# A change to a kernel

A Trainium2 kernel in raw Bass. Each change is traced through the code before it is run; then its result is given, and at the end why.

## The inputs

From the reference program:

~~~python
D_MODEL = 1024
BATCH = 1
SEQ = 256
DEPTH = 1
N_BRANCH = 4
BRANCH_W = D_MODEL // 4
POOL_WINDOWS = (2, 4, 8, 16)
POOL_GROUPS = len(POOL_WINDOWS)
POOL_GW = BRANCH_W // POOL_GROUPS
SG_HEADS = 4
SG_CHUNK = 128
SG_HD = BRANCH_W // SG_HEADS
CONV_WIDTH = 31
ATT_HEADS = 4
ATT_HD = BRANCH_W // ATT_HEADS
ATT_BLOCK = 128
COL_SIZES = (
    BRANCH_W,
    2 * BRANCH_W,
    2 * BRANCH_W,
    BRANCH_W,
    BRANCH_W,
    BRANCH_W,
    ATT_HEADS,
    N_BRANCH * D_MODEL,
)
COL_TOTAL = int(sum(COL_SIZES))
COL_SPLITS = tuple(int(i) for i in np.cumsum(COL_SIZES)[:-1])
N_EXPERTS = 64
TOP_K = 6
N_GROUPS = 8
TOPK_GROUPS = 4
EXPERT_FF = 256
SHARED_FF = 256
ROUTE_SCALE = 2.5
MOE_CHUNK = 128
EPS = 1e-6
N_MOD = 6
kernel_name = "hybrid_pool_sgmlp_conformer_fox_moe_adaln"
_drawn_inputs = setup_inputs
def setup_inputs(seed: int = 0) -> dict:
    key = jax.random.key(seed)
    ks = jax.random.split(key, 32)
    f32 = jnp.float32
    n = lambda i, shape: jax.random.normal(ks[i], shape, dtype=f32)
    L, D, E = DEPTH, D_MODEL, N_EXPERTS
    return {
        "x": n(0, (BATCH, SEQ, D)),
        "c": n(1, (BATCH, D)),
        "w_in": n(2, (L, D, COL_TOTAL)) * D ** -0.5,
        "b_f": 3.0 + 0.5 * n(3, (L, ATT_HEADS)),
        "pool_w": n(4, (L, POOL_GROUPS, POOL_GW, POOL_GW)) * POOL_GW ** -0.5,
        "pool_scale": 1.0 + 0.1 * n(5, (L, BRANCH_W)),
        "sg_ln_g": 1.0 + 0.1 * n(6, (L, BRANCH_W)),
        "sg_ln_b": 0.02 * n(7, (L, BRANCH_W)),
        "sg_w": n(8, (L, SG_HEADS, SG_CHUNK, SG_CHUNK)) * (0.5 * SG_CHUNK ** -0.5),
        "sg_b": 1.0 + 0.1 * n(9, (L, SG_HEADS, SG_CHUNK)),
        "conv_w": n(10, (L, CONV_WIDTH, BRANCH_W)) * CONV_WIDTH ** -0.5,
        "conv_b": 0.02 * n(11, (L, BRANCH_W)),
        "conv_ln_g": 1.0 + 0.1 * n(12, (L, BRANCH_W)),
        "conv_ln_b": 0.02 * n(13, (L, BRANCH_W)),
        "w_branch": n(14, (L, N_BRANCH, BRANCH_W, D)) * BRANCH_W ** -0.5,
        "w_out": n(15, (L, D, D)) * D ** -0.5,
        "mix_norm_g": 1.0 + 0.1 * n(16, (L, D)),
        "ffn_norm_g": 1.0 + 0.1 * n(17, (L, D)),
        "ada_w": n(18, (L, D, N_MOD * D)) * (0.5 * D ** -0.5),
        "ada_b": 0.02 * n(19, (L, N_MOD * D)),
        "router_w": n(20, (L, D, E)) * D ** -0.5,
        "router_bias": 0.01 * n(21, (L, E)),
        "exp_w1": n(22, (L, E, D, EXPERT_FF)) * D ** -0.5,
        "exp_w3": n(23, (L, E, D, EXPERT_FF)) * D ** -0.5,
        "exp_w2": n(24, (L, E, EXPERT_FF, D)) * EXPERT_FF ** -0.5,
        "shared_w1": n(25, (L, D, SHARED_FF)) * D ** -0.5,
        "shared_w3": n(26, (L, D, SHARED_FF)) * D ** -0.5,
        "shared_w2": n(27, (L, SHARED_FF, D)) * SHARED_FF ** -0.5,
        "final_norm_g": 1.0 + 0.1 * n(28, (D,)),
    }
def setup_inputs(seed=0):
    import zlib
    import numpy as np
    out = dict(_drawn_inputs(seed))
    spreads = {}
    factors = {'sg_ln_g': 3.095, 'sg_ln_b': 26.535, 'conv_b': 3.527, 'conv_ln_b': 3.761}
    for name, (base, spread) in spreads.items():
        noise = np.random.default_rng([zlib.crc32(name.encode()), seed]).standard_normal(out[name].shape)
        drawn = base * np.exp(spread * noise) if base else spread * noise
        out[name] = __import__('jax').numpy.asarray(drawn.astype(out[name].dtype))
    for name, factor in factors.items():
        out[name] = (out[name] * factor).astype(out[name].dtype)
    return out
~~~

## The kernel

This version passes the check below. Parts that the changes do not touch are left out, as marked.

~~~python
from contextlib import ExitStack
import concourse.bass as bass
from concourse import mybir
F32 = mybir.dt.float32
I32 = mybir.dt.int32
F32R = mybir.dt.float32r
ALU = mybir.AluOpType
ACT = mybir.ActivationFunctionType
AX = mybir.AxisListType.X
P = 128
D = 1024
T = 256
TB = T // P
KD = D // P
BW = 256
NB = 4
HEADS = 4
HD = BW // HEADS
TAPS = 31
E = 64
TOPK = 6
GROUPS = 8
TOPG = 4
ROUTE_SCALE = 2.5
FF = 256
CAP = 32
PAIRS = E // 2
MAX_PASS = P // CAP
EPS = 1e-6
NEG = -1e30
COL = {"pool": 0, "sg_u": 256, "sg_v": 512, "conv_a": 768, "conv_g": 1024, "q": 1280, "k": 1536,
       "v": 1792, "f": 2048, "gate": 2052}
RING_PAIRS = 2
SLOTS = 6 * RING_PAIRS
STEPS = PAIRS // RING_PAIRS
GROUP = 4
BODY_PAIRS = 2 * GROUP
BODIES = PAIRS // BODY_PAIRS
BODY_STEPS = BODY_PAIRS // RING_PAIRS
SPLIT = BODIES // 2
SPARE_PAIR = BODY_PAIRS - 1
SPAN = GROUP * P
UNIT = 2048
LOW, HIGH = slice(0, UNIT // 2), slice(UNIT // 2, UNIT)
MIX = ["conv_g", "conv_a", "q", "k", "v", "sg_v", "sg_u", "pool"]
CONV_AT = 4
LAG = 3
FIRST_READS = 6
AHEAD = 2
N_GATE = 16
N_EARLY = 8
ADA_AT = [0, 2, 1, 3, 4, 5, 8, 9, 6, 7, 10, 11]
CONV_FIRST = 15
def unit_plan():
    units = [("ada", i) for i in range(8)] + [("mix", i) for i in range(8)]
    for g in range(N_GATE):
        if g % 4 == 3:
            units.append(("branch", g // 4))
        units += [("gate", g), ("ada", 8 + g)]
    units += [("out", i) for i in range(4)] + [("sw1", 0), ("sw3", 0)]
    return units
UNITS = unit_plan()
SHIFT = -len(UNITS) % SLOTS
SLOT = {u: (i + SHIFT) % SLOTS for i, u in enumerate(UNITS)}
LAST = {SLOT[u]: u for u in UNITS}
BEFORE = {u: UNITS[i - SLOTS] for i, u in enumerate(UNITS) if i >= SLOTS}
FILLS = {u: i // SLOTS for i, u in enumerate(UNITS)}
CONST = {"ident": 128, "upper": 128, "strict": 128, "ones": 256,
         "fold": 64, "fold_f": HEADS, "inv": 512, "iota": CAP, "thr": 3, "mask": 384}
C_AT, C_W = {}, 0
# ... lines 71 to 73 left out
C_EARLY = C_AT["upper"]
PARAM = {"c": 8, "mix_g": 8, "shift_b": 8, "scale_b": 8, "pool_scale": 2, "conv_b": 2, "conv_g": 2, "conv_beta": 2,
         "conv_w": 2 * TAPS, "b_f": 1}
P_AT, P_W = {}, 0
# ... lines 78 to 80 left out
MISC = {"wf": KD * 32, "sg_w": HEADS * P, "pool_w": 2 * P, "sg_g": BW, "sg_beta": BW, "sg_bias": 2 * T}
M_AT, M_W = {}, 0
# ... lines 83 to 85 left out
OUT_BANK = [6, 7, 4, 5]
def decoder_layer(nc, a, out):
    with ExitStack() as ctx:
        def sb(name, shape, dt=F32):
            return ctx.enter_context(nc.sbuf_tensor(name, shape, dt))
        def sem(name):
            return ctx.enter_context(nc.semaphore(name))
# ... lines 93 to 111 left out
        x_sb = sb("x_sb", [P, TB, D])
        h2_hT = sb("h2_hT", [P, 4 * D])
        hT = h2_hT[:, 2 * D:].rearrange("p (k t) -> p k t", k=KD)
# ... lines 115 to 128 left out
        def mi(name, pattern, **kw):
            return misc[:, M_AT[name]:M_AT[name] + MISC[name]].rearrange(pattern, **kw)
# ... lines 131 to 136 left out
        PAD = TAPS - 1
        PP = 16
        KA = HD + 2
        reg2 = h2_hT[:, 0:2 * D]
        part = reg2[:, :].rearrange("p (i n) -> p i n", i=4)
        scale_b = reg2[:, 0:D]
# ... lines 143 to 152 left out
        with ExitStack() as mixing:
            def early(name, shape):
                return mixing.enter_context(nc.sbuf_tensor(name, shape, F32))
# ... lines 156 to 181 left out
            par = early("par", [P, P_W])
            crep = early("crep", [P, KD, 32])
            csig = early("csig", [P, KD])
            cact = early("cact", [P, KD])
            ada_c = early("ada_c", [P, 4, 4])
            a_c = early("a_c", [P, KD])
            s_c = early("s_c", [P, KD])
# ... lines 189 to 201 left out
        def gathered_at(parity, m, k):
            return xg[:, k // 2, k % 2 * GROUP + m, :] if parity else xg[:, m, k % 2 * GROUP + k // 2, :]
        def gathered_row(parity, k):
            return xg[:, k // 2, k % 2 * GROUP:(k % 2 + 1) * GROUP, :] if parity else xg[:, :, k % 2 * GROUP + k // 2, :]
# ... lines 206 to 220 left out
        sg1, th, hid = ch(FF), ch(FF), ch(FF)
        bank = [ctx.enter_context(nc.psum_tensor(f"bank{i}", [P, 512], F32)) for i in range(8)]
        B_UNIT = [0, 1]
        B_UNIT_0 = [0, 4]
        B_CAST = [3, 3, 3, 3, 3, 3, 3, 2]
        B_OUT = [0, 1, 2, 3]
        B_GATH, B_HID, B_Y = 4, 5, [6, 7]
        B_FIRST = [6, 3]
        B_SCORE = [0, 1]
        B_SHARED = [7, 4]
        landed = [sem(f"landed{s}") for s in range(SLOTS)]
# ... lines 232 to 236 left out
        w13_used = [sem(f"w13_used{r}") for r in range(RING_PAIRS)]
        w2_used = [sem(f"w2_used{r}") for r in range(RING_PAIRS)]
        names = """x_in const_in par_in misc_in late_in bias_in v_step a_step p_step
            final_in c_sig c_rep x_sq x_var x_rstd xn_done xT_done ada_done ada_read col_done acc_step ac_done h_done
            unit_done g_top f_half f_tiled f_done f_read exp_f cum_done cum_rows  conv_done
            q_done k_done tv_done sigv_done v_var v_rstd vn_done tu_done sigu_done
            sgw_done sg_done sg_y pooled_done pool_mm pool_y zero_done
            csum_done conv_c cvar_done conv_var conv_rstd conv_n conv_sig conv_y
# ... lines 245 to 250 left out
        S = {n: sem(n) for n in names}
        unit_read = [sem(f"unit_read{b}") for b in range(2)]
        def cn(name, lo=0, hi=None):
            at = C_AT[name]
            return const[:, at + lo:at + (CONST[name] if hi is None else hi)]
        def pr(name, lo=0, hi=None):
            at = P_AT[name]
            return par[:, at + lo:at + (PARAM[name] if hi is None else hi)]
        ident = cn("ident")
        def unit(u):
            return ring[:, SLOT[u], :]
        def linker(eng, s):
            count = [0]
            def link(ins):
                count[0] += 1
                ins.then_inc(s, 1)
                eng.wait_ge(s, count[0])
            return link
        def source(u):
            kind, i = u
            if kind == "ada":
                c = ADA_AT[i // 2] * 512
                return a["ada_w"][0, (i % 2) * 512:(i % 2 + 1) * 512, c:c + 512].rearrange("(k p) n -> p k n", p=P)
            if kind in ("mix", "gate"):
                c = COL[MIX[i]] if kind == "mix" else COL["gate"] + (i % 4) * D + (i // 4) * 256
                return a["w_in"][0, :, c:c + 256].rearrange("(k p) n -> p k n", p=P)
            if kind == "branch":
                return a["w_branch"][0, :, :, i * 256:(i + 1) * 256].rearrange("n (j p) d -> p (n j) d", p=P)
            if kind == "out":
                return a["w_out"][0, i * 256:(i + 1) * 256, :].rearrange("(j p) d -> p j d", p=P)
            return a["shared_" + kind[1:]][0].rearrange("(p k) f -> p (k f)", k=KD)
        def used_up(u):
            kind, i = u
            return {"ada": (S["ada_done"], i + 1) if i < N_EARLY else (S["acc_done"], i - N_EARLY + 1), "mix": (S["unit_done"], i + 1), "gate": (S["unit_done"], 9 + i),
                    "branch": (S["branch_done"], 4 * i + 4), "out": (S["out_mm"], 4), "sw1": (S["sh_done"], TB),
                    "sw3": (S["sh_done"], TB)}[kind]
        w13_src = [a[n][0].rearrange("e (p k) f -> e p (k f)", k=KD) for n in ("exp_w1", "exp_w3")]
# ... lines 288 to 290 left out
        def _(sp):
            sp.dma_start(x_sb[:, :, :], a["x"][0].rearrange("(b p) d -> p b d", p=P)).then_inc(S["x_in"], 16)
            for u in UNITS:
                if u in BEFORE:
# ... lines 295 to 300 left out
            def load_13(r, e, w, it, cols=slice(0, UNIT)):
                sp.dma_start(ring[:, 6 * r + 2 * e + w, cols],
                             w13_src[w][bass.ds(it * (2 * RING_PAIRS) + (2 * r + e), 1), :, cols].rearrange("e p n -> (e p) n"))\
                  .then_inc(w13_low[r] if cols == LOW else w13_landed[r], 16)
# ... lines 305 to 327 left out
            def load_spare_half(j):
                sp.wait_ge(*[(S["picked_done"], TB), (S["pair_gates"], 1)][j])
                sp.dma_start(spare_half[j], w2_src[2 * SPARE_PAIR][:, j * D:(j + 1) * D]).then_inc(spare_landed, 16)
# ... lines 331 to 366 left out
        def _(pool):
            link = linker(pool, S["p_step"])
            link(pool.memset(glu[:, :, 0:PAD], 0.0))
            def fill(t, value, count):
                pool.memset(t, value).then_inc(S["zero_done"], 1)
                pool.wait_ge(S["zero_done"], count)
            fill(zp[:, :, 0:PP], 0.0, 1)
            pool.wait_ge(S["ada_done"], N_EARLY)
            pool.dma_start(misc, a["misc"]).then_inc(S["misc_in"], 16)
            pool.dma_start(const[:, C_EARLY:], a["const"][:, C_EARLY:]).then_inc(S["misc_in"], 16)
            pool.dma_start(router[:, :, :], a["router_w"][0].rearrange("(p k) e -> p k e", k=KD)).then_inc(S["late_in"], 16)
            pool.dma_start(r_bias[:, :], a["router_bias"][0:1, :].partition_broadcast(P)).then_inc(S["late_in"], 16)
            fill(w2s[:, :, 0:PP], 0.0, 2)
            fill(w4s[:, :, 0:PP], 0.0, 3)
            fill(w8s[:, 0:PP], 0.0, 4)
            pool.wait_ge(S["xT_done"], 2 * KD)
            fill(qa[HD:KA, :, :], 1.0, 5)
            fill(ka[HD:KA, :, :], 1.0, 6)
            pool.wait_ge(S["sg_y"], 1)
            pool.wait_ge(S["pool_mm"], 1)
            pool.dma_start(shared_w2, a["shared_w2"][0].rearrange("(p j) d -> p (j d)", j=2)).then_inc(S["sw2_in"], 16)
            pool.wait_ge(S["pT_done"], HEADS)
            pool.wait_ge(S["av_done"], 1)
            for dst, v in ((gate_m, 2), (scale_b, 4), (shift_f, 3), (gate_f, 5)):
                pool.dma_start(dst, a["ada_bp"][0:1, v * D:(v + 1) * D].partition_broadcast(P)).then_inc(S["bias_in"], 16)
            pool.dma_start(scale_f, a["ffn_norm_g"][0:1, :].partition_broadcast(P)).then_inc(S["bias_in"], 16)
            pool.wait_ge(S["final_in"], 16)
            pool.wait_ge(S["last_scaled"], 1)
            pool.tensor_tensor(h2[:, 0, 512:D], h2[:, 0, 512:D], final_g[:, 512:D], ALU.mult).then_inc(S["last_done"], 1)
        @block.scalar
        def _(act):
# ... lines 398 to 400 left out
            act.wait_ge(S["par_in"], 16)
            act.activation(csig[:, :], pr("c"), ACT.Sigmoid).then_inc(S["c_sig"], 1)
            act.wait_ge(S["x_in"], 16)
            for tb in range(TB):
                link(act.activation(junk[:, :], x_sb[:, tb, :], ACT.Square, accum_out=ssq[:, tb:tb + 1]))
            act.activation(ssq[:, 2:4], ssq[:, 0:2], ACT.Copy, scale=1.0 / D).then_inc(S["x_sq"], 1)
            act.wait_ge(S["x_var"], 1)
            act.activation(rstd[:, 2:4], rstd[:, 0:2], ACT.Sqrt).then_inc(S["x_rstd"], 1)
            for i in range(4):
                act.wait_ge(S["ada_done"], 2 * i + 2)
                act.activation(part[:, i, :], bank[i][:, :], ACT.Copy).then_inc(S["ada_read"], 1)
                if i % 2:
                    act.wait_ge(S["xT_done"], 2 * KD)
                    act.wait_ge(S["ac_done"], i + 1)
                    for k in (2 * i, 2 * i + 1):
                        act.activation(hT[:, k, :], bank[4 + k // 2][:, (k % 2) * 256:(k % 2 + 1) * 256], ACT.Identity,
                                       bias=s_c[:, k:k + 1], scale=a_c[:, k:k + 1]).then_inc(S["h_done"], 1)
            def read_unit(i):
                act.wait_ge(S["unit_done"], i + 1)
            def ub(i):
                return bank[B_UNIT[i % 2]]
            read_unit(0)
            act.activation(sig_c[:, 0, :], bank[B_UNIT_0[0]][:, 0:T], ACT.Sigmoid).then_inc(S["g_top"], 1)
            act.activation(sig_c[:, 1, :], bank[B_UNIT_0[1]][:, 0:T], ACT.Sigmoid).then_inc(unit_read[0], 1)
            read_unit(2)
            act.wait_ge(S["f_half"], 1)
            act.activation(f_tiles[:, :], bank[7][:, 0:T], ACT.Copy).then_inc(S["f_tiled"], 1)
            act.wait_ge(S["zero_done"], 6)
            for h in range(HEADS):
                lo = 64 * (h % 2)
                ins = act.activation(qa[0:HD, h, :], ub(2)[lo:lo + HD, (h // 2) * T:(h // 2 + 1) * T], ACT.Copy,
                                     scale=HD ** -0.5)
                ins.then_inc(unit_read[0] if h == HEADS - 1 else S["q_done"], 1)
            act.wait_ge(S["f_read"], 2)
            link(act.activation(fz[:, 2, :], fz[:, 1, :], ACT.Exp, scale=-1.0))
            act.activation(fz[:, 1, :], fz[:, 2, :], ACT.Ln, bias=1.0).then_inc(S["exp_f"], 1)
            read_unit(3)
            for h in range(HEADS):
                lo = 64 * (h % 2)
                ins = act.activation(ka[0:HD, h, :], ub(3)[lo:lo + HD, (h // 2) * T:(h // 2 + 1) * T], ACT.Copy)
                ins.then_inc(unit_read[1] if h == HEADS - 1 else S["k_done"], 1)
            act.wait_ge(S["cum_done"], 2)
            act.dma_start(qa[HD:HD + 1, :, :], fz[:, 0:1, :]).then_inc(S["cum_rows"], 16)
            act.dma_start(ka[HD + 1:HD + 2, :, :], fz[:, 1:2, :]).then_inc(S["cum_rows"], 16)
            read_unit(4)
            act.activation(v_sb[:, :, :].rearrange("p b c -> p (b c)"), ub(4)[:, :], ACT.Copy)\
               .then_inc(unit_read[0], 1)
            def exps(h):
                act.wait_ge(S["logit_done"], 3 * (h + 1))
                for qb in range(2):
                    lo, n = (0, P) if qb == 0 else (P, T)
                    act.activation(prob[:, h, lo:lo + n], logit[:, h % 2, lo:lo + n], ACT.Exp,
                                   bias=nmax[:, h, qb:qb + 1], accum_out=psum_p[:, h, qb:qb + 1])\
                       .then_inc(S["exp_done"], 1)
            def probs_turned(h):
                act.wait_ge(S["pT_done"], h + 1)
                act.activation(probT[:, h, :], bank[4 + h][:, 0:384], ACT.Copy).then_inc(S["pT_read"], 1)
            exps(0)
            exps(1)
            read_unit(5)
            act.activation(zv[:, :, :].rearrange("p b c -> p (b c)"), ub(5)[:, :], ACT.Copy)\
               .then_inc(unit_read[1], 1)
            exps(2)
            exps(3)
            read_unit(6)
            act.activation(zu[:, :, :].rearrange("p b c -> p (b c)"), ub(6)[:, :], ACT.Copy)\
               .then_inc(unit_read[0], 1)
            probs_turned(0)
            probs_turned(1)
# ... lines 470 to 472 left out
            act.wait_ge(S["tv_done"], 1)
            act.activation(tv[:, :, :], tv[:, :, :], ACT.Sigmoid).then_inc(S["sigv_done"], 1)
            act.wait_ge(S["tu_done"], 1)
            act.activation(tu[:, :, :], tu[:, :, :], ACT.Sigmoid).then_inc(S["sigu_done"], 1)
            probs_turned(2)
            probs_turned(3)
            act.wait_ge(S["v_var"], 1)
            act.activation(rstd[:, 14:16], rstd[:, 12:14], ACT.Sqrt).then_inc(S["v_rstd"], 1)
            act.wait_ge(S["av_done"], 1)
            act.activation(y[:, 3, :, :].rearrange("p j t -> p (j t)"), bank[4][:, :], ACT.Copy).then_inc(S["av_y"], 1)
            for g in range(N_GATE):
                read_unit(8 + g)
                if g >= LAG + 2:
                    act.wait_ge(S["gb_done"], g - LAG - 1)
                act.activation(sig[:, g % (LAG + 2), :], ub(g)[:, :], ACT.Sigmoid).then_inc(unit_read[g % 2], 1)
                if g == CONV_AT:
                    act.wait_ge(S["conv_var"], 1)
                    act.activation(mean_c[:, :], rs_c[:, :], ACT.Sqrt).then_inc(S["conv_rstd"], 1)
                    act.wait_ge(S["conv_n"], 2)
                    act.activation(sq_c[:, :, :], conv[:, :, :], ACT.Sigmoid).then_inc(S["conv_sig"], 1)
            def square_2(k):
                cols = slice((k % 2) * 512, (k % 2 + 1) * 512)
# ... lines 495 to 497 left out
            def root_2(tb):
                act.wait_ge(S["x2_var"], tb + 1)
                act.activation(rstd[:, 6 + tb:7 + tb], rstd[:, 4 + tb:5 + tb], ACT.Sqrt).then_inc(S["x2_rstd"], 1)
# ... lines 501 to 506 left out
            def leading(tb):
                act.activation(h_part[0][:, tb, :, :], h2[:, tb, :].rearrange("p (q k) -> p k q", k=KD), ACT.Copy)\
                   .then_inc(S["part_done"], 1)
            def score_halves(tb):
                act.wait_ge(S["sc_half"], tb + 1)
                act.activation(sc_T[:, tb, 0:P], bank[B_SCORE[tb]][:, 0:P], ACT.Copy).then_inc(S["sc_read"], 1)
            def scores(tb):
                act.wait_ge(S["sc_mm"], tb + 1)
                act.activation(score[:, tb, :], bank[B_SCORE[tb]][:, P:P + E], ACT.Sigmoid).then_inc(S["score_done"], 1)
# ... lines 516 to 529 left out
            def shared_sigmoid(tb):
                act.wait_ge(S["sh_done"], tb + 1)
                act.activation(hid_s[:, tb, :], bank[B_SHARED[tb]][:, 0:FF], ACT.Sigmoid).then_inc(S["sh_sig"], 1)
# ... lines 533 to 582 left out
        def _(dve):
            link = linker(dve, S["v_step"])
            dve.wait_ge(S["c_sig"], 1)
            link(dve.tensor_tensor(cact[:, :], csig[:, :], pr("c"), ALU.mult))
            dve.tensor_copy(crep[:, :, :], cact[:, :].unsqueeze(2).to_broadcast([P, KD, 32])).then_inc(S["c_rep"], 1)
            dve.wait_ge(S["x_sq"], 1)
            link(dve.tensor_scalar(rstd[:, 0:2], ssq[:, 2:4], EPS, None, ALU.add))
            dve.reciprocal(rstd[:, 0:2], rstd[:, 0:2]).then_inc(S["x_var"], 1)
            dve.wait_ge(S["x_rstd"], 1)
            for tb in range(TB):
                dve.tensor_scalar(xn[:, tb, :], x_sb[:, tb, :], rstd[:, 2 + tb:3 + tb], None, ALU.mult)\
                   .then_inc(S["xn_done"], 1)
            for i in range(4):
                dve.wait_ge(S["col_done"], i + 1)
                at = slice(4 * (i // 2), 4 * (i // 2) + 4)
                link(dve.tensor_reduce(ada_c[:, i, :], bank[i][:, :].rearrange("p (c q r) -> p c q r", c=4, q=4)[:, :, :, 0],
                                       AX, ALU.add))
                if i % 2 == 0:
                    dve.tensor_tensor(s_c[:, at], ada_c[:, i, :], pr("shift_b")[:, at], ALU.add).then_inc(S["ac_done"], 1)
                else:
                    link(dve.tensor_tensor(ada_c[:, i, :], ada_c[:, i, :], pr("scale_b")[:, at], ALU.add))
                    dve.scalar_tensor_tensor(out=a_c[:, at], in0=ada_c[:, i, :], scalar=1.0, in1=pr("mix_g")[:, at],
                                             op0=ALU.add, op1=ALU.mult).then_inc(S["ac_done"], 1)
                    dve.wait_ge(S["ac_done"], i + 1)
                    dve.wait_ge(S["xT_done"], 2 * KD)
                    for k in (2 * i - 2, 2 * i - 1):
                        dve.tensor_scalar(hT[:, k, :], bank[4 + k // 2][:, (k % 2) * 256:(k % 2 + 1) * 256], a_c[:, k:k + 1],
                                          s_c[:, k:k + 1], ALU.mult, ALU.add).then_inc(S["h_done"], 1)
            dve.wait_ge(S["misc_in"], 32)
            for h in range(HEADS):
                dve.tensor_tensor(sgw[:, h, :], sgw[:, h, :], cn("upper"), ALU.mult).then_inc(S["sgw_done"], 1)
            dve.wait_ge(S["unit_done"], 2)
            dve.wait_ge(S["g_top"], 1)
            dve.wait_ge(unit_read[0], 1)
            dve.wait_ge(S["p_step"], 1)
            dve.tensor_tensor(glu[:, :, PAD:PAD + T], bank[1][:, :].rearrange("p (j t) -> p j t", j=2),
                              sig_c[:, :, :], ALU.mult).then_inc(unit_read[1], 1)
            dve.wait_ge(S["f_done"], 1)
            dve.tensor_scalar(fz[:, 0, :], bank[7][0:HEADS, T:2 * T], par[0:HEADS, P_AT["b_f"]:P_AT["b_f"] + 1], None,
                              ALU.add).then_inc(S["f_read"], 1)
            dve.wait_ge(S["f_read"], 1)
            dve.scalar_tensor_tensor(out=fz[:, 1, :], in0=fz[:, 0, :], scalar=-1.0, in1=fz[:, 0, :],
# ... lines 625 to 631 left out
            dve.tensor_scalar(fz[:, 1, :], fz[:, 0, :], -1.0, None, ALU.mult).then_inc(S["cum_done"], 1)
# ... lines 633 to 662 left out
                dve.sem_inc(S["acc_done"], 1)
# ... lines 664 to 752 left out
                dve.tensor_tensor(o, bank[4 + g % 2][:, :], sig[:, g % (LAG + 2), :], ALU.mult).then_inc(S["gb_done"], 1)
# ... lines 754 to 970 left out
        def _(pe):
            def mm(o, lhsT, rhs, start=True, stop=True):
                return pe.matmul(o, lhsT, rhs, start=start, stop=stop, skip_group_check=True)
            def ready(u):
                pe.wait_ge(landed[SLOT[u]], 16 * (FILLS[u] + 1))
            pe.wait_ge(S["const_in"], 16)
            def ada(i):
                u = ("ada", i)
                ready(u)
                w = unit(u).rearrange("p (k n) -> p k n", k=4)
                for q in range(4):
                    ins = mm(bank[i // 2][32 * q:32 * q + 32, :], crep[:, 4 * (i % 2) + q, :], w[:, q, :], i % 2 == 0, i % 2 == 1)
                ins.then_inc(S["ada_done"], 1)
            def columns(i):
                pe.wait_ge(S["ada_read"], i + 1)
                for c in range(4):
                    ins = pe.transpose(bank[i][:, c * P:(c + 1) * P], part[:, i, c * P:(c + 1) * P], ident)
                ins.then_inc(S["col_done"], 1)
            def keep_busy(count):
                pe.wait_ge(S["ac_done"], 1)
                for i in range(count):
                    mm(bank[0][:, 256:512], ident, x_sb[:, 0, 0:256])
            pe.wait_ge(S["c_rep"], 1)
            for i in range(3):
                ada(i)
            for tb in range(TB):
                pe.wait_ge(S["xn_done"], tb + 1)
                for k in range(KD):
                    pe.transpose(bank[4 + k // 2][:, (k % 2) * T + tb * P:(k % 2) * T + (tb + 1) * P],
                                 xn[:, tb, k * P:(k + 1) * P], ident).then_inc(S["xT_done"], 1)
            columns(0)
            ada(3)
            ada(4)
            columns(1)
            ada(5)
            keep_busy(1)
            columns(2)
            ada(6)
            keep_busy(3)
            ada(7)
            keep_busy(1)
            columns(3)
            keep_busy(1)
            def begin_unit(i, u):
                ready(u)
                if i >= 2:
                    pe.wait_ge(unit_read[i % 2], i // 2)
                return bank[B_UNIT[i % 2]], unit(u).rearrange("p (k n) -> p k n", k=KD)
            def forget_sum():
                pe.wait_ge(S["f_tiled"], 1)
                mm(bank[7][0:HEADS, T:2 * T], cn("fold_f"), f_tiles[:, :]).then_inc(S["f_done"], 1)
            def channels(i, u, between=None):
                b, w = begin_unit(i, u)
                for m in range(2):
                    if m and between:
                        between()
                    for k in range(KD):
                        ins = mm(b[:, m * T:(m + 1) * T], w[:, k, m * P:(m + 1) * P], hT[:, k, :], k == 0, k == KD - 1)
                ins.then_inc(S["unit_done"], 1)
            def tokens(i, u):
                b, w = begin_unit(i, u)
                for tb in range(TB):
                    for k in range(KD):
                        ins = mm(b[:, tb * BW:(tb + 1) * BW], hT[:, k, tb * P:(tb + 1) * P], w[:, k, :], k == 0, k == KD - 1)
                ins.then_inc(S["unit_done"], 1)
            def logits(h):
                b = bank[4 + h]
                mm(b[:, 0:P], qa[:, h, 0:P], ka[:, h, 0:P])
                mm(b[:, P:P + T], qa[:, h, P:T], ka[:, h, :]).then_inc(S["logits_done"], 1)
            def turn_probs(h):
                pe.wait_ge(S["prob_done"], 2 * h + 2)
                for q in range(3):
                    ins = pe.transpose(bank[4 + h][:, q * P:(q + 1) * P], prob[:, h, q * P:(q + 1) * P], ident)
                ins.then_inc(S["pT_done"], 1)
            pe.wait_ge(S["h_done"], KD // 2)
            w = begin_unit(0, ("mix", 0))[1]
            for half in range(2):
                if half:
                    pe.wait_ge(S["h_done"], KD)
                for m in range(2):
                    for k in range(half * (KD // 2), (half + 1) * (KD // 2)):
                        ins = mm(bank[B_UNIT_0[m]][:, 0:T], w[:, k, m * P:(m + 1) * P], hT[:, k, :], k == 0, k == KD - 1)
            ins.then_inc(S["unit_done"], 1)
            channels(1, ("mix", 1))
            channels(2, ("mix", 2))
            pe.wait_ge(S["misc_in"], 32)
            for k in range(KD):
                ins = mm(bank[7][32 * (k % 4):32 * (k % 4) + 32, 0:T], wf[:, k, :], hT[:, k, :], k < 4, k >= 4)
            ins.then_inc(S["f_half"], 1)
            channels(3, ("mix", 3), forget_sum)
            tokens(4, ("mix", 4))
            pe.wait_ge(unit_read[0], 2)
            pe.wait_ge(unit_read[1], 2)
            pe.wait_ge(S["cum_rows"], 32)
            for h in range(HEADS):
                logits(h)
            tokens(5, ("mix", 5))
            channels(6, ("mix", 6))
            turn_probs(0)
            turn_probs(1)
            channels(7, ("mix", 7))
            turn_probs(2)
            turn_probs(3)
            def attend():
                pe.wait_ge(unit_read[0], 3)
                for h in range(HEADS):
                    pe.wait_ge(S["pT_read"], HEADS if h == 0 else h + 1)
                    lo, c = 64 * (h % 2), (h // 2) * T
                    vh = slice(h * HD, (h + 1) * HD)
                    mm(bank[4][lo:lo + HD, c:c + P], v_sb[:, 0, vh], probT[:, h, 0:P])
                    mm(bank[4][lo:lo + HD, c + P:c + T], v_sb[:, 0, vh], probT[:, h, P:T], True, False)
                    ins = mm(bank[4][lo:lo + HD, c + P:c + T], v_sb[:, 1, vh], probT[:, h, T:T + P], False, True)
                ins.then_inc(S["av_done"], 1)
            def spatial():
                pe.wait_ge(S["vn_done"], TB)
                pe.wait_ge(S["sgw_done"], HEADS)
                for h in range(HEADS):
                    lo, c = 64 * (h % 2), (h // 2) * T
                    for tb in range(TB):
                        ins = mm(bank[5][lo:lo + HD, c + tb * P:c + (tb + 1) * P], zv[:, tb, h * HD:(h + 1) * HD],
                                 sgw[:, h, :])
                ins.then_inc(S["sg_done"], 1)
            def pool_linear():
                pe.wait_ge(S["pooled_done"], 1)
                for j in range(2):
                    ins = mm(bank[6][:, j * T:(j + 1) * T], pool_w[:, j, :], pooled[:, j, :])
                ins.then_inc(S["pool_mm"], 1)
# ... lines 1098 to 1122 left out
            for g in range(N_GATE):
                channels(8 + g, ("gate", g))
                if g == 0:
                    attend()
                if g == 1:
                    spatial()
                    pool_linear()
                if g == CONV_AT - 1:
                    pe.wait_ge(S["conv_done"], 2 * TAPS)
                    channel_sum(bank[7], conv, S["csum_done"])
                if g == CONV_AT:
# ... lines 1134 to 1177 left out
            def route_sum(tb):
                pe.wait_ge(S["sc_read"], tb + 1)
                mm(bank[B_SCORE[tb]][:, P:P + E], sc_T[:, tb, 0:P], cn("fold")).then_inc(S["sc_mm"], 1)
# ... lines 1181 to 1374 left out
_INS = ["x", "w_in", "w_branch", "w_out", "ffn_norm_g", "ada_w", "router_w", "router_bias", "exp_w1", "exp_w3", "exp_w2",
        "shared_w1", "shared_w3", "shared_w2", "final_norm_g"]
def kernel(**inputs):
# ... lines 1378 to 1387 left out
    aps = {n[:-5]: nc.dram_tensor(n, v.shape, mybir.dt.from_np(v.dtype), kind="ExternalInput").ap()
           for n, v in arrays.items()}
    out = nc.dram_tensor("out_dram", (1, T, D), F32, kind="ExternalOutput").ap()
# ... lines 1391 to 1394 left out
~~~

## The check

Each version is built for the chip and then run in the instruction-level simulator with its race detector on. The run must end, and the outputs must be finite and agree with the reference within bounds. A version can fail by a data race, a semaphore race, a deadlock, NaN or inf, wrong values, a read of memory that it has not written, or a refusal by the build. The simulator fills memory that was never written with NaN and refuses most reads of bytes that still belong to an earlier tile.

## Change 1, to the kernel above

~~~diff
--- before.py
+++ after.py
@@ -49,10 +49,18 @@
 AHEAD = 2
 N_GATE = 16
 N_EARLY = 8
+QUARTERS = 4
+QK = KD // QUARTERS
+QUARTER_AT = 768
+QUARTER_W = 1024
+QUARTER_COLS = [256, 0, 512, 768]
 ADA_AT = [0, 2, 1, 3, 4, 5, 8, 9, 6, 7, 10, 11]
 CONV_FIRST = 15
 def unit_plan():
-    units = [("ada", i) for i in range(8)] + [("mix", i) for i in range(8)]
+    units = []
+    for q in range(QUARTERS):
+        units += [("ada", 2 * q), ("ada", 2 * q + 1), ("quarter", q)]
+    units += [("mix", i) for i in range(4, 8)]
     for g in range(N_GATE):
         if g % 4 == 3:
             units.append(("branch", g // 4))
@@ -182,6 +190,7 @@
             par = early("par", [P, P_W])
             crep = early("crep", [P, KD, 32])
             csig = early("csig", [P, KD])
+            one_c = early("one_c", [P, 1])
             cact = early("cact", [P, KD])
             ada_c = early("ada_c", [P, 4, 4])
             a_c = early("a_c", [P, KD])
@@ -221,7 +230,7 @@
         sg1, th, hid = ch(FF), ch(FF), ch(FF)
         bank = [ctx.enter_context(nc.psum_tensor(f"bank{i}", [P, 512], F32)) for i in range(8)]
         B_UNIT = [0, 1]
-        B_UNIT_0 = [0, 4]
+        B_COLS = [3, 4, 5, 6]
         B_CAST = [3, 3, 3, 3, 3, 3, 3, 2]
         B_OUT = [0, 1, 2, 3]
         B_GATH, B_HID, B_Y = 4, 5, [6, 7]
@@ -237,8 +246,8 @@
         w13_used = [sem(f"w13_used{r}") for r in range(RING_PAIRS)]
         w2_used = [sem(f"w2_used{r}") for r in range(RING_PAIRS)]
         names = """x_in const_in par_in misc_in late_in bias_in v_step a_step p_step
-            final_in c_sig c_rep x_sq x_var x_rstd xn_done xT_done ada_done ada_read col_done acc_step ac_done h_done
-            unit_done g_top f_half f_tiled f_done f_read exp_f cum_done cum_rows  conv_done
+            final_in c_sig c_rep x_sq x_var x_rstd xn_done xT_done ada_done ada_read col_done early_step early_done quarter_done acc_step ac_done h_done
+            unit_done f_half f_tiled f_done f_read exp_f cum_done cum_rows  conv_done
             q_done k_done tv_done sigv_done v_var v_rstd vn_done tu_done sigu_done
             sgw_done sg_done sg_y pooled_done pool_mm pool_y zero_done
             csum_done conv_c cvar_done conv_var conv_rstd conv_n conv_sig conv_y
@@ -257,6 +266,8 @@
             at = P_AT[name]
             return par[:, at + lo:at + (PARAM[name] if hi is None else hi)]
         ident = cn("ident")
+        def unit_bank(i):
+            return i if i < 4 else B_UNIT[i % 2]
         def unit(u):
             return ring[:, SLOT[u], :]
         def linker(eng, s):
@@ -268,6 +279,11 @@
             return link
         def source(u):
             kind, i = u
+            if kind == "ada" and i < N_EARLY:
+                c = (i % 2) * D + (i // 2) * 256
+                return a["ada_w"][0, :, c:c + 256].rearrange("(k p) n -> p k n", p=P)
+            if kind == "quarter":
+                return a["w_in"][0, i * QK * P:(i + 1) * QK * P, QUARTER_AT:QUARTER_AT + QUARTER_W].rearrange("(k p) n -> p k n", p=P)
             if kind == "ada":
                 c = ADA_AT[i // 2] * 512
                 return a["ada_w"][0, (i % 2) * 512:(i % 2 + 1) * 512, c:c + 512].rearrange("(k p) n -> p k n", p=P)
@@ -281,7 +297,8 @@
             return a["shared_" + kind[1:]][0].rearrange("(p k) f -> p (k f)", k=KD)
         def used_up(u):
             kind, i = u
-            return {"ada": (S["ada_done"], i + 1) if i < N_EARLY else (S["acc_done"], i - N_EARLY + 1), "mix": (S["unit_done"], i + 1), "gate": (S["unit_done"], 9 + i),
+            return {"ada": (S["ada_done"], i + 1) if i < 2 else (S["early_done"], i - 1) if i < N_EARLY else (S["acc_done"], i - N_EARLY + 1),
+                    "quarter": (S["quarter_done"], i + 1) if i < QUARTERS - 1 else (S["unit_done"], 4), "mix": (S["unit_done"], i + 1), "gate": (S["unit_done"], 9 + i),
                     "branch": (S["branch_done"], 4 * i + 4), "out": (S["out_mm"], 4), "sw1": (S["sh_done"], TB),
                     "sw3": (S["sh_done"], TB)}[kind]
         w13_src = [a[n][0].rearrange("e (p k) f -> e p (k f)", k=KD) for n in ("exp_w1", "exp_w3")]
@@ -367,11 +384,12 @@
         def _(pool):
             link = linker(pool, S["p_step"])
             link(pool.memset(glu[:, :, 0:PAD], 0.0))
+            link(pool.memset(one_c[:, :], 1.0))
             def fill(t, value, count):
                 pool.memset(t, value).then_inc(S["zero_done"], 1)
                 pool.wait_ge(S["zero_done"], count)
             fill(zp[:, :, 0:PP], 0.0, 1)
-            pool.wait_ge(S["ada_done"], N_EARLY)
+            pool.wait_ge(S["early_done"], N_EARLY - 2)
             pool.dma_start(misc, a["misc"]).then_inc(S["misc_in"], 16)
             pool.dma_start(const[:, C_EARLY:], a["const"][:, C_EARLY:]).then_inc(S["misc_in"], 16)
             pool.dma_start(router[:, :, :], a["router_w"][0].rearrange("(p k) e -> p k e", k=KD)).then_inc(S["late_in"], 16)
@@ -406,22 +424,20 @@
             act.activation(ssq[:, 2:4], ssq[:, 0:2], ACT.Copy, scale=1.0 / D).then_inc(S["x_sq"], 1)
             act.wait_ge(S["x_var"], 1)
             act.activation(rstd[:, 2:4], rstd[:, 0:2], ACT.Sqrt).then_inc(S["x_rstd"], 1)
-            for i in range(4):
-                act.wait_ge(S["ada_done"], 2 * i + 2)
-                act.activation(part[:, i, :], bank[i][:, :], ACT.Copy).then_inc(S["ada_read"], 1)
-                if i % 2:
-                    act.wait_ge(S["xT_done"], 2 * KD)
-                    act.wait_ge(S["ac_done"], i + 1)
-                    for k in (2 * i, 2 * i + 1):
-                        act.activation(hT[:, k, :], bank[4 + k // 2][:, (k % 2) * 256:(k % 2 + 1) * 256], ACT.Identity,
-                                       bias=s_c[:, k:k + 1], scale=a_c[:, k:k + 1]).then_inc(S["h_done"], 1)
+            act.wait_ge(S["ada_done"], 2)
+            act.activation(part[:, 0, :], bank[B_COLS[0]][:, :], ACT.Copy).then_inc(S["ada_read"], 1)
+            for q in range(QUARTERS):
+                k = QK * q + 1
+                act.wait_ge(S["xT_done"], 2 * QK * (q + 1))
+                act.wait_ge(S["ac_done"], 2 * (q + 1))
+                act.activation(hT[:, k, :], bank[4 + q][:, T:2 * T], ACT.Identity,
+                               bias=s_c[:, k:k + 1], scale=a_c[:, k:k + 1]).then_inc(S["h_done"], 1)
             def read_unit(i):
                 act.wait_ge(S["unit_done"], i + 1)
             def ub(i):
-                return bank[B_UNIT[i % 2]]
+                return bank[unit_bank(i)]
             read_unit(0)
-            act.activation(sig_c[:, 0, :], bank[B_UNIT_0[0]][:, 0:T], ACT.Sigmoid).then_inc(S["g_top"], 1)
-            act.activation(sig_c[:, 1, :], bank[B_UNIT_0[1]][:, 0:T], ACT.Sigmoid).then_inc(unit_read[0], 1)
+            act.activation(sig_c[:, :, :].rearrange("p j t -> p (j t)"), ub(0)[:, :], ACT.Sigmoid).then_inc(unit_read[0], 1)
             read_unit(2)
             act.wait_ge(S["f_half"], 1)
             act.activation(f_tiles[:, :], bank[7][:, 0:T], ACT.Copy).then_inc(S["f_tiled"], 1)
@@ -435,6 +451,7 @@
             link(act.activation(fz[:, 2, :], fz[:, 1, :], ACT.Exp, scale=-1.0))
             act.activation(fz[:, 1, :], fz[:, 2, :], ACT.Ln, bias=1.0).then_inc(S["exp_f"], 1)
             read_unit(3)
+            act.wait_ge(unit_read[1], 1)
             for h in range(HEADS):
                 lo = 64 * (h % 2)
                 ins = act.activation(ka[0:HD, h, :], ub(3)[lo:lo + HD, (h // 2) * T:(h // 2 + 1) * T], ACT.Copy)
@@ -455,11 +472,11 @@
             def probs_turned(h):
                 act.wait_ge(S["pT_done"], h + 1)
                 act.activation(probT[:, h, :], bank[4 + h][:, 0:384], ACT.Copy).then_inc(S["pT_read"], 1)
-            exps(0)
-            exps(1)
             read_unit(5)
             act.activation(zv[:, :, :].rearrange("p b c -> p (b c)"), ub(5)[:, :], ACT.Copy)\
                .then_inc(unit_read[1], 1)
+            exps(0)
+            exps(1)
             exps(2)
             exps(3)
             read_unit(6)
@@ -478,13 +495,17 @@
             probs_turned(3)
             act.wait_ge(S["v_var"], 1)
             act.activation(rstd[:, 14:16], rstd[:, 12:14], ACT.Sqrt).then_inc(S["v_rstd"], 1)
+            def gate_read(g):
+                read_unit(8 + g)
+                if g >= LAG + 2:
+                    act.wait_ge(S["gb_done"], g - LAG - 1)
+                act.activation(sig[:, g % (LAG + 2), :], ub(8 + g)[:, :], ACT.Sigmoid).then_inc(unit_read[g % 2], 1)
+            gate_read(0)
             act.wait_ge(S["av_done"], 1)
             act.activation(y[:, 3, :, :].rearrange("p j t -> p (j t)"), bank[4][:, :], ACT.Copy).then_inc(S["av_y"], 1)
             for g in range(N_GATE):
-                read_unit(8 + g)
-                if g >= LAG + 2:
-                    act.wait_ge(S["gb_done"], g - LAG - 1)
-                act.activation(sig[:, g % (LAG + 2), :], ub(g)[:, :], ACT.Sigmoid).then_inc(unit_read[g % 2], 1)
+                if g:
+                    gate_read(g)
                 if g == CONV_AT:
                     act.wait_ge(S["conv_var"], 1)
                     act.activation(mean_c[:, :], rs_c[:, :], ACT.Sqrt).then_inc(S["conv_rstd"], 1)
@@ -592,27 +613,48 @@
             for tb in range(TB):
                 dve.tensor_scalar(xn[:, tb, :], x_sb[:, tb, :], rstd[:, 2 + tb:3 + tb], None, ALU.mult)\
                    .then_inc(S["xn_done"], 1)
-            for i in range(4):
-                dve.wait_ge(S["col_done"], i + 1)
-                at = slice(4 * (i // 2), 4 * (i // 2) + 4)
-                link(dve.tensor_reduce(ada_c[:, i, :], bank[i][:, :].rearrange("p (c q r) -> p c q r", c=4, q=4)[:, :, :, 0],
-                                       AX, ALU.add))
-                if i % 2 == 0:
-                    dve.tensor_tensor(s_c[:, at], ada_c[:, i, :], pr("shift_b")[:, at], ALU.add).then_inc(S["ac_done"], 1)
+            def early(i):
+                u = ("ada", i)
+                q, half = i // 2, i % 2
+                w = unit(u).rearrange("p (k n) -> p k n", k=KD)
+                acc = part[:, q, half * 256:half * 256 + 256]
+                dve.wait_ge(landed[SLOT[u]], 16 * (FILLS[u] + 1))
+                for k in range(KD):
+                    if k:
+                        dve.wait_ge(S["early_step"], KD * (i - 2) + k)
+                        ins = dve.scalar_tensor_tensor(out=acc, in0=w[:, k, :], scalar=cact[:, k:k + 1], in1=acc, op0=ALU.mult, op1=ALU.add)
+                    else:
+                        ins = dve.tensor_scalar(acc, w[:, k, :], cact[:, k:k + 1], None, ALU.mult)
+                    ins.then_inc(S["early_step"], 1)
+                dve.wait_ge(S["early_step"], KD * (i - 1))
+                dve.sem_inc(S["early_done"], 1)
+            def shift_and_scale(q):
+                at = slice(QK * q, QK * (q + 1))
+                dve.wait_ge(S["col_done"], q + 1)
+                if q == 0:
+                    link(dve.tensor_reduce(ada_c[:, q, :], bank[B_COLS[0]][:, :].rearrange("p (c q r) -> p c q r", c=4, q=4)[:, :, :, 0],
+                                           AX, ALU.add))
+                    sums = ada_c[:, q, :]
                 else:
-                    link(dve.tensor_tensor(ada_c[:, i, :], ada_c[:, i, :], pr("scale_b")[:, at], ALU.add))
-                    dve.scalar_tensor_tensor(out=a_c[:, at], in0=ada_c[:, i, :], scalar=1.0, in1=pr("mix_g")[:, at],
-                                             op0=ALU.add, op1=ALU.mult).then_inc(S["ac_done"], 1)
-                    dve.wait_ge(S["ac_done"], i + 1)
-                    dve.wait_ge(S["xT_done"], 2 * KD)
-                    for k in (2 * i - 2, 2 * i - 1):
-                        dve.tensor_scalar(hT[:, k, :], bank[4 + k // 2][:, (k % 2) * 256:(k % 2 + 1) * 256], a_c[:, k:k + 1],
-                                          s_c[:, k:k + 1], ALU.mult, ALU.add).then_inc(S["h_done"], 1)
+                    sums = bank[B_COLS[q]][:, 0:4]
+                dve.tensor_tensor(s_c[:, at], sums[:, 0:2], pr("shift_b")[:, at], ALU.add).then_inc(S["ac_done"], 1)
+                link(dve.tensor_tensor(ada_c[:, q, 2:4], sums[:, 2:4], pr("scale_b")[:, at], ALU.add))
+                dve.scalar_tensor_tensor(out=a_c[:, at], in0=ada_c[:, q, 2:4], scalar=1.0, in1=pr("mix_g")[:, at],
+                                         op0=ALU.add, op1=ALU.mult).then_inc(S["ac_done"], 1)
+                dve.wait_ge(S["ac_done"], 2 * (q + 1))
+                dve.wait_ge(S["xT_done"], 2 * QK * (q + 1))
+                k = QK * q
+                dve.tensor_scalar(hT[:, k, :], bank[4 + q][:, 0:T], a_c[:, k:k + 1], s_c[:, k:k + 1], ALU.mult, ALU.add)\
+                   .then_inc(S["h_done"], 1)
+            shift_and_scale(0)
+            for q in range(1, QUARTERS):
+                early(2 * q)
+                early(2 * q + 1)
+                shift_and_scale(q)
             dve.wait_ge(S["misc_in"], 32)
             for h in range(HEADS):
                 dve.tensor_tensor(sgw[:, h, :], sgw[:, h, :], cn("upper"), ALU.mult).then_inc(S["sgw_done"], 1)
             dve.wait_ge(S["unit_done"], 2)
-            dve.wait_ge(S["g_top"], 1)
             dve.wait_ge(unit_read[0], 1)
             dve.wait_ge(S["p_step"], 1)
             dve.tensor_tensor(glu[:, :, PAD:PAD + T], bank[1][:, :].rearrange("p (j t) -> p j t", j=2),
@@ -973,63 +1015,84 @@
                 return pe.matmul(o, lhsT, rhs, start=start, stop=stop, skip_group_check=True)
             def ready(u):
                 pe.wait_ge(landed[SLOT[u]], 16 * (FILLS[u] + 1))
-            pe.wait_ge(S["const_in"], 16)
             def ada(i):
                 u = ("ada", i)
                 ready(u)
-                w = unit(u).rearrange("p (k n) -> p k n", k=4)
-                for q in range(4):
-                    ins = mm(bank[i // 2][32 * q:32 * q + 32, :], crep[:, 4 * (i % 2) + q, :], w[:, q, :], i % 2 == 0, i % 2 == 1)
+                w = unit(u).rearrange("p (k n) -> p k n", k=KD)
+                for k in range(KD):
+                    ins = mm(bank[B_COLS[0]][32 * (k % 4):32 * (k % 4) + 32, 256 * i:256 * i + 256], crep[:, k, :], w[:, k, :],
+                             k < 4, k >= 4)
                 ins.then_inc(S["ada_done"], 1)
-            def columns(i):
-                pe.wait_ge(S["ada_read"], i + 1)
+            def turn_x(q):
+                for tb in range(TB):
+                    pe.wait_ge(S["xn_done"], tb + 1)
+                    for k in range(QK):
+                        pe.transpose(bank[4 + q][:, k * T + tb * P:k * T + (tb + 1) * P],
+                                     xn[:, tb, (QK * q + k) * P:(QK * q + k + 1) * P], ident).then_inc(S["xT_done"], 1)
+            def columns():
+                pe.wait_ge(S["ada_read"], 1)
                 for c in range(4):
-                    ins = pe.transpose(bank[i][:, c * P:(c + 1) * P], part[:, i, c * P:(c + 1) * P], ident)
+                    ins = pe.transpose(bank[B_COLS[0]][:, c * P:(c + 1) * P], part[:, 0, c * P:(c + 1) * P], ident)
+                ins.then_inc(S["col_done"], 1)
+            def column_sums(q):
+                pe.wait_ge(S["early_done"], 2 * q)
+                for c in range(4):
+                    ins = mm(bank[B_COLS[q]][:, c:c + 1], part[:, q, c * P:(c + 1) * P], one_c[:, :])
                 ins.then_inc(S["col_done"], 1)
             def keep_busy(count):
-                pe.wait_ge(S["ac_done"], 1)
                 for i in range(count):
-                    mm(bank[0][:, 256:512], ident, x_sb[:, 0, 0:256])
+                    mm(bank[0][0:32, 0:256], crep[:, 0, :], crep[:, :, :].rearrange("p k n -> p (k n)"))
+            def quarter(q, i):
+                w = unit(("quarter", q)).rearrange("p (k n) -> p k n", k=QK)
+                for m in range(2):
+                    for k in range(QK):
+                        at = QUARTER_COLS[i] + m * P
+                        ins = mm(bank[unit_bank(i)][:, m * T:(m + 1) * T], w[:, k, at:at + P], hT[:, QK * q + k, :],
+                                 q == 0 and m == 0 and k == 0, q == QUARTERS - 1 and k == QK - 1)
+                if q == QUARTERS - 1:
+                    ins.then_inc(S["unit_done"], 1)
+                return ins
             pe.wait_ge(S["c_rep"], 1)
-            for i in range(3):
-                ada(i)
-            for tb in range(TB):
-                pe.wait_ge(S["xn_done"], tb + 1)
-                for k in range(KD):
-                    pe.transpose(bank[4 + k // 2][:, (k % 2) * T + tb * P:(k % 2) * T + (tb + 1) * P],
-                                 xn[:, tb, k * P:(k + 1) * P], ident).then_inc(S["xT_done"], 1)
-            columns(0)
-            ada(3)
-            ada(4)
-            columns(1)
-            ada(5)
-            keep_busy(1)
-            columns(2)
-            ada(6)
-            keep_busy(3)
-            ada(7)
-            keep_busy(1)
-            columns(3)
-            keep_busy(1)
+            keep_busy(5)
+            ada(0)
+            ada(1)
+            pe.wait_ge(S["const_in"], 16)
+            turn_x(0)
+            columns()
+            turn_x(1)
+            pe.wait_ge(S["p_step"], 2)
+            for q in range(QUARTERS):
+                pe.wait_ge(S["h_done"], QK * (q + 1))
+                ready(("quarter", q))
+                for i in range(3):
+                    quarter(q, i)
+                if q == 0:
+                    turn_x(2)
+                    turn_x(3)
+                if q + 1 < QUARTERS:
+                    column_sums(q + 1)
+                if q + 1 < QUARTERS:
+                    quarter(q, 3).then_inc(S["quarter_done"], 1)
+                else:
+                    quarter(q, 3)
             def begin_unit(i, u):
                 ready(u)
-                if i >= 2:
-                    pe.wait_ge(unit_read[i % 2], i // 2)
-                return bank[B_UNIT[i % 2]], unit(u).rearrange("p (k n) -> p k n", k=KD)
+                pe.wait_ge(unit_read[i % 2], 1 if i == 4 else i // 2)
+                return bank[unit_bank(i)], unit(u).rearrange("p (k n) -> p k n", k=KD)
             def forget_sum():
                 pe.wait_ge(S["f_tiled"], 1)
                 mm(bank[7][0:HEADS, T:2 * T], cn("fold_f"), f_tiles[:, :]).then_inc(S["f_done"], 1)
-            def channels(i, u, between=None):
+            def channels(i, u):
                 b, w = begin_unit(i, u)
                 for m in range(2):
-                    if m and between:
-                        between()
                     for k in range(KD):
                         ins = mm(b[:, m * T:(m + 1) * T], w[:, k, m * P:(m + 1) * P], hT[:, k, :], k == 0, k == KD - 1)
                 ins.then_inc(S["unit_done"], 1)
-            def tokens(i, u):
+            def tokens(i, u, between=None):
                 b, w = begin_unit(i, u)
                 for tb in range(TB):
+                    if tb and between:
+                        between()
                     for k in range(KD):
                         ins = mm(b[:, tb * BW:(tb + 1) * BW], hT[:, k, tb * P:(tb + 1) * P], w[:, k, :], k == 0, k == KD - 1)
                 ins.then_inc(S["unit_done"], 1)
@@ -1042,35 +1105,20 @@
                 for q in range(3):
                     ins = pe.transpose(bank[4 + h][:, q * P:(q + 1) * P], prob[:, h, q * P:(q + 1) * P], ident)
                 ins.then_inc(S["pT_done"], 1)
-            pe.wait_ge(S["h_done"], KD // 2)
-            w = begin_unit(0, ("mix", 0))[1]
-            for half in range(2):
-                if half:
-                    pe.wait_ge(S["h_done"], KD)
-                for m in range(2):
-                    for k in range(half * (KD // 2), (half + 1) * (KD // 2)):
-                        ins = mm(bank[B_UNIT_0[m]][:, 0:T], w[:, k, m * P:(m + 1) * P], hT[:, k, :], k == 0, k == KD - 1)
-            ins.then_inc(S["unit_done"], 1)
-            channels(1, ("mix", 1))
-            channels(2, ("mix", 2))
             pe.wait_ge(S["misc_in"], 32)
             for k in range(KD):
                 ins = mm(bank[7][32 * (k % 4):32 * (k % 4) + 32, 0:T], wf[:, k, :], hT[:, k, :], k < 4, k >= 4)
             ins.then_inc(S["f_half"], 1)
-            channels(3, ("mix", 3), forget_sum)
-            tokens(4, ("mix", 4))
+            tokens(4, ("mix", 4), forget_sum)
+            tokens(5, ("mix", 5))
             pe.wait_ge(unit_read[0], 2)
-            pe.wait_ge(unit_read[1], 2)
             pe.wait_ge(S["cum_rows"], 32)
             for h in range(HEADS):
                 logits(h)
-            tokens(5, ("mix", 5))
             channels(6, ("mix", 6))
+            channels(7, ("mix", 7))
             turn_probs(0)
             turn_probs(1)
-            channels(7, ("mix", 7))
-            turn_probs(2)
-            turn_probs(3)
             def attend():
                 pe.wait_ge(unit_read[0], 3)
                 for h in range(HEADS):
@@ -1123,8 +1171,10 @@
             for g in range(N_GATE):
                 channels(8 + g, ("gate", g))
                 if g == 0:
+                    turn_probs(2)
+                    turn_probs(3)
+                if g == 1:
                     attend()
-                if g == 1:
                     spatial()
                     pool_linear()
                 if g == CONV_AT - 1:
~~~

### Trace

1. Hunks in order.
 - Constants and `unit_plan`: four `quarter` units replace mix 0 to 3. The count stays 8+4+4=16, so `len(UNITS)` and `SHIFT` keep their values.
 - New `one_c` [P,1]. `B_COLS=[3,4,5,6]` replaces `B_UNIT_0`.
 - Semaphores `early_step`, `early_done`, `quarter_done` are added; `g_top` is removed.
 - `unit_bank`, `source`, `used_up`: new banks, sources and release points.
 - Pool: memsets `one_c`; waits `early_done` 6.
 - ACT: one `part` copy, `hT` odd k, `sig_c` in one op, a wait before `ka`, `zv` before `exps`, `gate_read(0)` before `av_y`.
 - DVE: `early`, `shift_and_scale`; the `g_top` wait goes.
 - PE: `ada` 0 and 1, `turn_x`, `column_sums`, `quarter`, a new unit order; `turn_probs(2)` and `(3)` move to g=0, `attend` to g=1.

2. Ring. The order is a0 a1 q0 a2 a3 q1 a4 a5 q2 a6 a7 q3 m4 m5 m6 m7 gate0 ada8. The first 12 fill the 12 slots. m4 follows a0 (`ada_done` 1), m6 follows q0 (`quarter_done` 1), m7 follows a2 (`early_done` 1), ada8 follows q1, gate3 follows q3 (`unit_done` 4). `quarter(q, 3)` is the last PE reader of quarter q, and the Trainium skill gives matmuls program-order completion. `early_done` is raised only after `dve.wait_ge(S["early_step"], KD * (i - 1))`: 8 for i=2, 48 for i=7, so all reads of the slot are complete. The printed releases are sound. The SP loop body is partly left out.

3. Sources. Quarter: rows 256q to 256q+255, columns 768 to 1791, viewed [128, 2, 1024] = 2048 elements, one unit. `QUARTER_COLS` 256, 0, 512, 768 gives columns 1024, 768, 1280, 1536: conv_g, conv_a, q, k, the order of `MIX`. Early ada i: column (i%2)*1024 + 256*(i//2), 8x256 = 2048. Values agree.

4. Start of PE. `keep_busy(5)` needs only `crep`, covered by `c_rep`. `ident` is first read in `turn_x(0)`, after the `const_in` wait. `ada(0)` writes bank 3 columns 0 to 255 in four quadrants, k<4 starting and k>=4 adding. `ada(1)` then starts in columns 256 to 511; it clears bits but not data, and the first group is already finished. ACT copies after `ada_done` 2, and the transposes rewrite bank 3 after `ada_read` 1.

5. Quarter accumulation: does `start` only at q=0, m=0, k=0 lose the m=1 half? The start matmul covers 128 partitions, so it clears the bank's bits in all four quadrants; m=1, k=0 finds clear bits in columns 256 to 511 and overwrites. Banks 0 to 3 hold one unit each and nothing else starts there until q=3. Bank 3 held the transposed columns; the DVE reduce of them is waited by `link`, and `h_done` 2 comes later. `quarter(0, 3)` follows that wait.

6. Column sums. q=1 writes bank 4 columns 0 to 3 after `h_done` 2, meaning both `hT` reads of bank 4 are done. q=2 writes bank 5 after `h_done` 4, q=3 bank 6 after 6. Could ACT alone supply a count of 2? Its second `hT` write needs `ac_done` 4, hence `col_done` 2, which PE issues only after the first wait. The count needs both engines. Each start wipes bits only, so the four single-column results remain. `one_c` is covered by `pe.wait_ge(S["p_step"], 2)`, and the Pool links keep DVE's wait for 1 exact. `part[:, q, 0:256]` is shift and 256 to 511 is scale, so output column c belongs to k=2q+c: correct for `sums[:, 0:2]` and `[:, 2:4]`. These DVE adds have one PSUM input each.

7. `early` chain: k=1 of i=2 waits 1, k=7 waits 7, i=3 k=1 waits 9. i=3 k=0 has no step wait of its own, but `early(2)` ended on 8. `cact` was linked. The read-modify-write is ordered.

8. `xT_done` comes in fours per quarter: 4, 8, 12, 16, matching `2 * QK * (q + 1)`. `turn_x(2)` and `(3)` write banks 6 and 7 while the next DVE/ACT reads of x concern bank 5. The Pool wait `early_done` 6 implies `col_done` 3, issued after `turn_x(3)`; the `misc` DMA is therefore still after the transposes and after every `crep` read.

9. Units 4 and on. Unit 4 returns to bank 0 and waits `unit_read[0]` 1, unit 0's read. Unit 5 waits `unit_read[1]` 2: glu on DVE, then `ka`, ordered by the new `act.wait_ge(unit_read[1], 1)`. Logits wait `unit_read[0]` 2 for `qa`; `ka` was covered in unit 5. Units 6 and 7 wait 3, gate 0 waits 4. `glu` needs the whole of `sig_c`, now signalled by `unit_read[0]` 1. Counts hold.

10. Deadlock at `forget_sum`? It waits `f_tiled`, for which ACT needs `unit_done` 3 and `f_half`, both issued earlier on PE. ACT then waits `f_read` 2, which follows `f_done`. Next `ka`, `cum_done`, units 4 and 5, and `exps`. PE issues unit 5 before the logits, and `zv` before `exps` matches it. The chain runs forward.

11. Probabilities: gate 0 needs `unit_read[0]` 4, given by `zu` before `probs_turned(0)`. `turn_probs(2)` and `(3)` come after, and ACT's `probs_turned(2)` and `(3)` wait for them, then `gate_read(0)`, then `av_done`. PE's gate 1 needs unit 7's read, and `attend` follows it. ACT lines 470 to 472 and the DVE body there are left out; nothing printed ties unit 7's read to `attend`.

12. One access pattern is new in kind. ACT reads `bank[4 + q][:, T:2 * T]` and DVE reads `bank[4 + q][:, 0:T]`, both released by `ac_done` 2(q+1) and the same `xT_done`. Formerly ACT used banks 5 and 7, DVE 4 and 6. Nothing orders the two reads: they overlap in time on one bank and all four quadrants. The Trainium skill's PSUM page says such a pair raises a collision on silicon, read against read included. Byte-wise there is no race, since neither writes and the columns are disjoint. Whether this check's detector counts two reads as a bank conflict is not settled by any printed line.

13. Weighing. Values, counts, releases and order hold in the printed lines. The riskiest new access is the paired read of bank 4+q: no line closes it as a bank conflict, though the disjoint read-only bytes close it as a data race. The forecast is a narrow pass; if it fails, the paired read is met first, at q=0, as a bank conflict.

Verdict before the run: it passes the check (chance of passing: 57 in 100).

### Result

The version failed with a data race.

~~~text
PsumBankConflict: PSUM bank conflict (core 0): DVE READ(bank4) and the earlier Activation READ(bank4) both use PSUM bank 4, partitions 0-31, and nothing orders them: the earlier instruction is Activation instruction #9 and engine DVE is only synchronized with Activation instructions through #8.
Prior Instruction I-707 : ACT Activation wait:S[ac_done]>=2 out=[dt.float32@h2_hT_set+2304:[[4096, 128], [1, 256]]] in=[dt.float32@bank4_set+256:[[512, 128], [1, 256]], dt.float32@s_c_set+1:[[8, 128], [1, 1]], dt.float32@a_c_set+1:[[8, 128], [1, 1]], 0] func=ActivationFunctionType.Identity  update:S[h_done]++1
Current Instruction I-1435 : DVE TensorScalarPtr wait:S[xT_done]>=4 out=[dt.float32@h2_hT_set+2048:[[4096, 128], [1, 256]]] in=[dt.float32@bank4_set:[[512, 128], [1, 256]], dt.float32@a_c_set:[[8, 128], [1, 1]], dt.float32@s_c_set:[[8, 128], [1, 1]]] op0=AluOpType.mult reverse0=False op1=AluOpType.add reverse1=False apply_transpose=False is_tensor_scalar_addr=False is_scalar_tensor_tensor=False is_tensor_tensor_scan=False negate_second_output=False  update:S[h_done]++1
~~~

## Trying a fix

Step 12 found it: at q=0 the Activation read of bank4+256 released by `ac_done`>=2 and the DVE read of bank4 released by `xT_done`>=4 are unordered. A repair can order each quarter's pair or keep the two reads in different banks; ACT waiting for DVE's `h_done` covers banks 4 to 7.

~~~diff
--- before.py
+++ after.py
@@ -431,4 +431,5 @@
                 act.wait_ge(S["xT_done"], 2 * QK * (q + 1))
                 act.wait_ge(S["ac_done"], 2 * (q + 1))
+                act.wait_ge(S["h_done"], QK * q + 1)
                 act.activation(hT[:, k, :], bank[4 + q][:, T:2 * T], ACT.Identity,
                                bias=s_c[:, k:k + 1], scale=a_c[:, k:k + 1]).then_inc(S["h_done"], 1)
~~~

Before quarter q ACT has given q increments of `h_done`, so 2q+1 requires q+1 from DVE. DVE cannot run a quarter ahead: its next `col_done` follows PE's wait for 2(q+1), which includes ACT's later increment. The count is exact and no cycle forms, because DVE does not wait for ACT within the quarter. The remaining risk is a second fault in the reordered attention part, where some DVE and ACT lines are left out. Chance of passing: 77 in 100.

The patched version passed the check.

The run confirms that the added ACT wait closes the reported conflict and that no further fault shows in this check, so the risk named in the reordered attention part did not appear; the patched version was not run on a chip. The patch cures the fault. It gives up any overlap of the two `hT` writes within each quarter: ACT's odd k now follows DVE's even k. Everything else of the change stays.

## Why change 1 failed

PSUM is guarded by bank × quadrant, so ACT and DVE need an order even when both only read disjoint columns. The rule comes from the message and the Trainium skill's PSUM page. Before the change, ACT read banks 5 and 7 and DVE 4 and 6, so these reads shared no bank; the change has both engines read bank 4+q in quarter q. On a chip, ScalarE-read with VectorE-read there raised `PSUM_COLLISION` and mostly gave wrong data when the streams overlapped. This kernel on a chip: not run.

The trace in hindsight. Step 12 named the exact pair, banks and release. Step 13 kept it open as a bank conflict, yet it wrote that "order hold in the printed lines", which is false for this pair, and it set "the disjoint read-only bytes close it as a data race" against it. Leaning to a pass on that ground supposed that the check compares only bytes. No printed line said so, and the PSUM page cited in step 12 says that read against read and disjoint columns both collide. With no wait printed between the two reads, that was reason to lean to a failure before the run.

Step 12 also called the overlap certain ("they overlap in time"). The code shows only that nothing prevents it; the message reports missing order, not a measured overlap.

The recounts in steps 1, 2, 7, 8 and 9 hold: 16 units, `early_step` 8 and 48, `xT_done` in fours, `unit_read` values 1 to 4. One formula in step 6 is loose: k=2q+c fits only the shift columns 0 and 1, while the scale columns 2 and 3 belong to k=2q+c-2, as the slices of `sums` have it. The trace named no second fault, and the patched version met none.

To carry over. When a change lets two of PE, ACT and DVE access the same quadrant of one PSUM bank, look for waits that order the two accesses, even if both only read and their columns are disjoint, because the unit of conflict is bank × quadrant. Where a repair adds a wait on a semaphore that both engines raise, check that the count cannot be reached without the other engine's access.
